# A change to a kernel

A Trainium2 kernel in raw Bass. Each change is traced through the code before it is run; then its result is given, and at the end why.

## The inputs

From the reference program:

~~~python
D_MODEL = 1024
BATCH = 1
SEQ = 128
DEPTH = 2
DEC_BATCH = 1
DEC_SEQ = 512
PAST_LEN = 128
GRID_W = 64
N_HEADS = 8
QK_NOPE = 64
QK_ROPE = 32
V_DIM = 64
Q_RANK = 384
KV_RANK = 256
ROPE_BASE = 10000.0
Q_BLOCK = 128
HY_WIDTH = 512
HY_ORDER = 2
HY_BANDS = 16
HY_EMB = 1 + 2 * HY_BANDS
HY_HIDDEN = 64
SHORT_K = 3
P_HEADS = 8
N_KEYS = 128
N_EXPERTS = N_KEYS * N_KEYS
KEY_DIM = 256
KEY_HALF = KEY_DIM // 2
P_TOPK = 16
TOK_BLOCK = 128
IN_COLS = Q_RANK + KV_RANK + QK_ROPE + (HY_ORDER + 1) * HY_WIDTH + 2 * D_MODEL
EPS = 1e-6
kernel_name = 'hybrid_mla_hyena_peer_diffusion_step'
_drawn_inputs = setup_inputs
def setup_inputs(seed: int = 0) -> dict:
    key = jax.random.key(seed)
    ks = iter(jax.random.split(key, 40))
    def nrm(shape, s):
        return jax.random.normal(next(ks), shape, jnp.float32) * s
    D = D_MODEL
    return {
        'x_prompt': nrm((BATCH, SEQ, D), 1.0),
        'x_sample': nrm((DEC_BATCH, DEC_SEQ, D), 1.0),
        'cache_ckv': nrm((DEC_BATCH, DEPTH, PAST_LEN, KV_RANK), 1.0),
        'cache_krope': nrm((DEC_BATCH, DEPTH, PAST_LEN, QK_ROPE), 1.0),
        'c': nrm((DEC_BATCH, D), 1.0),
        'c_ctx': nrm((D,), 1.0),
        'w_ada': nrm((DEPTH, D, 6 * D), 0.5 * D ** -0.5),
        'b_ada': nrm((DEPTH, 6 * D), 0.01),
        'norm_mix': 1.0 + nrm((DEPTH, D), 0.02),
        'norm_ffn': 1.0 + nrm((DEPTH, D), 0.02),
        'w_in': nrm((DEPTH, D, IN_COLS), D ** -0.5),
        'q_norm': 1.0 + nrm((DEPTH, Q_RANK), 0.02),
        'kv_norm': 1.0 + nrm((DEPTH, KV_RANK), 0.02),
        'w_uq': nrm((DEPTH, Q_RANK, N_HEADS * (QK_NOPE + QK_ROPE)), Q_RANK ** -0.5),
        'w_ukv': nrm((DEPTH, KV_RANK, N_HEADS * (QK_NOPE + V_DIM)), KV_RANK ** -0.5),
        'w_oa': nrm((DEPTH, N_HEADS * V_DIM, D), (N_HEADS * V_DIM) ** -0.5),
        'w_ob': nrm((DEPTH, HY_WIDTH, D), HY_WIDTH ** -0.5),
        'w_out': nrm((DEPTH, D, D), D ** -0.5),
        'hy_conv_w': nrm((DEPTH, SHORT_K, (HY_ORDER + 1) * HY_WIDTH), SHORT_K ** -0.5),
        'hy_conv_b': nrm((DEPTH, (HY_ORDER + 1) * HY_WIDTH), 0.01),
        'hy_w1': nrm((DEPTH, HY_EMB, HY_HIDDEN), HY_EMB ** -0.5),
        'hy_b1': nrm((DEPTH, HY_HIDDEN), 0.1),
        'hy_w2': nrm((DEPTH, HY_HIDDEN, HY_HIDDEN), HY_HIDDEN ** -0.5),
        'hy_b2': nrm((DEPTH, HY_HIDDEN), 0.1),
        'hy_w3': nrm((DEPTH, HY_HIDDEN, HY_ORDER * 2 * HY_WIDTH), 0.1 * HY_HIDDEN ** -0.5),
        'hy_decay': jax.random.uniform(next(ks), (DEPTH, HY_ORDER, 2, HY_WIDTH), jnp.float32, 1.0, 10.0),
        'hy_bias': nrm((DEPTH, HY_ORDER, HY_WIDTH), 0.1),
        'peer_wq': nrm((DEPTH, D, P_HEADS * KEY_DIM), D ** -0.5),
        'peer_keys': nrm((DEPTH, P_HEADS, 2, N_KEYS, KEY_HALF), KEY_HALF ** -0.5),
        'peer_u': nrm((DEPTH, N_EXPERTS, D), D ** -0.5),
        'peer_v': nrm((DEPTH, N_EXPERTS, D), P_HEADS ** -0.5),
        'final_norm': 1.0 + nrm((D,), 0.02),
    }
def setup_inputs(seed=0):
    import zlib
    import numpy as np
    out = dict(_drawn_inputs(seed))
    spreads = {}
    factors = {'cache_ckv': 5.988,
     'cache_krope': 8.0,
     'b_ada': 3.922,
     'norm_mix': 2.967,
     'norm_ffn': 4.453,
     'q_norm': 8.0,
     'kv_norm': 2.831,
     'hy_conv_b': 6.536,
     'final_norm': 2.899}
    for name, (base, spread) in spreads.items():
        noise = np.random.default_rng([zlib.crc32(name.encode()), seed]).standard_normal(out[name].shape)
        drawn = base * np.exp(spread * noise) if base else spread * noise
        out[name] = __import__('jax').numpy.asarray(drawn.astype(out[name].dtype))
    for name, factor in factors.items():
        out[name] = (out[name] * factor).astype(out[name].dtype)
    return out
~~~

## The kernel

This version passes the check below. Parts that the changes do not touch are left out, as marked.

~~~python
import math
from contextlib import ExitStack
from itertools import chain, islice
import concourse.bass as bass
import numpy as np
from concourse import mybir
D, KD = 1024, 8
DEPTH, SEQ, DEC_SEQ, PAST, GRID_W = 2, 128, 512, 128, 64
NH, NOPE, ROPE, VD, QR, KVR = 8, 64, 32, 64, 384, 256
HQ = NOPE + ROPE
HYW, HID, EMB, BANDS = 512, 64, 33, 16
PH, NK, TOPK = 8, 128, 16
NHP = 2 * PH
# ... lines 14 to 17 left out
TILES = (SEQ + DEC_SEQ) // 128
# ... lines 19 to 51 left out
class Group:
    def __init__(self, name):
        self.name, self.latent = name, name == "s"
        self.t0, self.nt, self.nk, self.gi = (1, 4, 5, 1) if self.latent else (0, 1, 1, 0)
# ... lines 56 to 63 left out
        if self.latent:
            self.o = dict(xn=0, cqraw=0, kvraw=1536, cqn=2688, ckvn=4224, qT=0, KT=4096, V=9216, prob=11776, probT=13056,
                          attn=14336, cqnT=9216, ckvT=11776, q_tm=13056, rope=14592,
# ... lines 67 to 69 left out
        else:
            self.o = dict(xn=0, cqraw=1024, kvraw=1408, cqn=1696, ckvn=2080, qT=3744, KT=4768, V=5792, prob=6304, probT=6560,
                          attn=6816, cqnT=2336, ckvT=2720, q_tm=2976, rope=0,
# ... lines 73 to 76 left out
    def lo(self, i):
        return i % 4 if self.latent else 2 + i % 3
# ... lines 79 to 88 left out
    def out_bank(self, q):
        return q % 8 if self.latent else 2 + q % 6
    def totals(self):
# ... lines 92 to 98 stand in the diff
            U_ps=2 * self.ny, ub=4 if self.latent else 0, uo=4 if self.latent else 0, Ym=4 if self.latent else 2, Yc=2 * self.ny,
            y_ps=8, y=8, mg_ps=32 - 3 * EARLY * self.latent, **{n: EARLY * self.latent for n in ("ea_th", "ea", "eb_ps", "eb_th")},
            ea_ps=2 * EARLY * self.latent, th=16 - 2 * EARLY * self.latent, mm=8, mg=8, dgr=4, row_ps=8, row=8, out_ps=4 * nt, r2=4 * nt, xadd=4 * nt,
            ss2=nt, h2=nt, tr2=8, hT2=8, **{n: NHP * len(self.parts) for n in ("qh_ps", "qh", "sc_ps", "sc")}, ctx=32 if self.latent else 0,
            state=0 if self.latent else 32)
    def pace(self):
        nt, k = self.nt, self.T / 512
        at = [20 * k] + [10] * nt + [15] + [8] * nt + [8, 10] + [4.5] * (NH * nt) + [10] + [8 * k + 2] * (6 if self.latent else 12)
# ... lines 107 to 113 left out
DENSE = [(layer, g) for layer in range(DEPTH) for g in GR]
ADA_FIRST = 9
ADA_PIECES = DEPTH * 24
def starts():
    out, at = [], {n: 0 for n in GR[0].totals()}
# ... lines 119 to 123 left out
START = starts()
def weight_loads():
    out = []
    for d, (layer, g) in enumerate(DENSE):
        nt = g.nt
        if d == 0:
            out += [((d, "ada", i), 2048, None, ("ada_ps", i + 1)) for i in range(ADA_FIRST)]
        at = START[d]
        def free(n, v, at=at):
            return n, at[n] + v
        out += [((d, "qc"), KD * QR, None, free("qkv_ps", 2 * nt)), ((d, "kvc"), KD * (KVR + ROPE), None, free("qkv_ps", 2 * nt)),
                ((d, "uq"), 3 * 768, None, free("q_ps", nt)), ((d, "ukv"), 2048, None, free("v_ps", nk_of(g)))]
# ... lines 136 to 148 left out
        else:
            out += hy + [((d, "dft"), 512, "hT", free("y_ps", 8))]
            out += [load for i in range(4) for load in gates[i]]
        out += [((d, "out", i), 2048, g.o["out3"] if g.latent and i == 3 else None, free("out_ps", 4 * (nt - 1) + i + 1)) for i in range(4)]
        out += [((d, "keys"), 2048, g.o["keys"], free("sc_ps", NHP * len(g.parts)))]
# ... lines 154 to 159 left out
    placed, held, at = {}, [], 0
# ... lines 161 to 177 left out
def by_vector(layer, m):
    beside_queries = FIRST_QUERY * TOKEN <= m < (FIRST_QUERY + NHP) * TOKEN
    beside_prompt = layer < DEPTH - 1 and PROMPT_FROM * TOKEN <= m < PROMPT_TO * TOKEN
    return 1 if (beside_queries or beside_prompt) and m % TOKEN == TOKEN - 1 else 0
def expert_slots():
    used, pe_n, dve_n, out, before, last = [0] * NB, 0, 0, {}, {}, {}
# ... lines 184 to 188 left out
    for layer in range(DEPTH):
        for n in range(SLOTS):
# ... lines 191 to 193 left out
            out["p", layer, n] = (n % QUAD, layer * QUADS + n // QUAD + 1, "acc", dve_n)
        for m in range(STEPS_S):
            own = HALF - by_vector(layer, m)
            for i in range(HALF):
# ... lines 198 to 201 left out
                out["s", layer, m * HALF + i] = (b, used[b], "v_pe", pe_n) if i < own else (b, used[b], "acc", dve_n)
# ... lines 203 to 206 left out
def spread(pace, first, steps, end):
    order, done, at, whole = [], 0, 0.0, sum(pace[first:]) * end
    for k, us in enumerate(pace):
        order.append("D")
# ... lines 211 to 216 left out
PIECES = 8
INLINE = {4: 0}
FILTER_PASSES = 2 * DEPTH
# ... lines 220 to 225 stand in the diff
    for k in range(len(GR[0].pace())):
        first.append("P")
        upto = min(more, -(-more * (k + 1) // MODULATION_BESIDE))
# ... lines 229 to 233 left out
    for layer in range(DEPTH):
        pace = GR[1].pace()
        wq = len(pace) - 2 * (NHP + 1)
# ... lines 237 to 241 left out
        at = [k for k, name in enumerate(order) if name == "D"]
        assert "E" not in order[at[wq + 4]:]
        order = order[:at[wq + 4] + 1]
        order += ["G"] + ["D"] * 4 + ["V", "R1"] + ["D"] * 4 + ["V", "V", "R1"] + ["D"] * 4 + ["V", "V", "R1", "D"]
        more = layer + 1 < DEPTH
        second, between = NHP, [f"R{j}" for j in (2, 3, 4) for _ in range(PIECES)]
        points, given, first, last = (len(GR[0].pace()) if more else 0), 0, TOKENS + 11, TOKENS_S - 10
        for m in range(5, TOKENS_S + 1):
            order.append("V")
            if second:
                order.append("D")
                second -= 1
            elif between and (more or m < TOKENS or m % 3 == 0):
# ... lines 255 to 269 left out
def dense_first(order):
    out, at, point = [], 0, -1
    for name in order:
        point += name == "P"
        if name == "D" and at or name == "P" and at and point not in BEHIND:
            out.insert(at, name)
            at += 1
        elif name == "V":
            at = len(out)
            out.append(name)
        else:
            out.append(name)
    return out
# ... lines 283 to 289 stand in the diff
    ctx = ExitStack()
    with ctx:
        def sb(name, words, dt=f32, parts=128):
            return ctx.enter_context(nc.sbuf_tensor("sb_" + name, [parts, words], dt))
        xflat = sb("x", TILES * D)
        x = xflat[:, :].rearrange("p (t d) -> p t d", d=D)
        hT = sb("hT", KD * 512)
        g2 = sb("g2", 2 * D)[:, :].rearrange("p (g d) -> p g d", g=2)
        ring = sb("ring", RING)
        gbufs = sb("gbufs", 4 * 2 * D)
        keep = sb("keep", 4096)
        h2p = sb("h2p", D)
        arena = sb("arena", ARENA)
        dgeflat = sb("dge", NB * 128)
        eacc = sb("eacc", D)[:, :]
        idx, idx_v = sb("idx", TILES * SLOTS, u32), sb("idx_v", SLOTS, u32)
        gwt = sb("gwt", TILES * SLOTS)
        ident, ones = sb("ident", 128), sb("ones", 128)
        cfm, cth = sb("cfm", 16), sb("cth", 16)
        mods = [sb(f"mod{i}", 96)[:, :].rearrange("p (c g) -> p c g", g=2) for i in range(DEPTH)]
        folds = [sb(f"fold{i}", 48)[:, :].rearrange("p (v c g) -> p v c g", v=3, g=2) for i in range(DEPTH)]
        lvec = sb("lvec", DEPTH * 64)[:, :].rearrange("p (l w) -> p l w", l=DEPTH)
# ... lines 312 to 315 left out
        negt = sb("negt", TILES)
# ... lines 317 to 320 left out
        st = sb("st", 64)
# ... lines 322 to 324 left out
        ps = ctx.enter_context(nc.psum_tensor("ps", [128, 8, 512], f32))
# ... lines 326 to 329 left out
        Z = {n: sem(n) for n in SHARED_SEMS}
        gath = [sem(f"gath{b}") for b in range(NB)]
        gath_u, gath_v = ([sem(f"gath_{half}{b}") for b in range(QUAD)] for half in "uv")
        S = {n: sem("g_" + n) for n in GROUP_SEMS}
        load_sem = [Z[f"load{i}"] for i in range(LOAD_SEMS)]
        def counted(d):
            def at(name, v):
                return S[name], START[d][name] + v
# ... lines 338 to 424 left out
        dge = dgeflat[:, :].rearrange("p (n m) -> p n m", m=128)
# ... lines 426 to 474 left out
        def _(sp):
# ... lines 476 to 503 left out
            for n, (key, words, fixed, _) in enumerate(LOADS):
# ... lines 505 to 509 left out
                if kind == "qc" and not g.latent:
                    if layer:
                        sp.wait_ge(S["dgr"], START[d - 1]["dgr"] + 4)
# ... lines 513 to 519 left out
                if d == 0 and kind == "ukv":
                    sp.dma_start(x[:, 1:TILES, :], I["x"][SEQ:SEQ + DEC_SEQ].rearrange("(t p) d -> p t d", p=128)).then_inc(Z["x_in"], 16)
                if kind == "uq" and g.latent:
                    sp.wait_ge(Z["arrived"], 4 * (layer + 1))
                    v = views["s"]
                    sp.dma_start(v.ckvn[:, 0, :], I["cache_ckv"][layer]).then_inc(S["ctx"], 16)
                    sp.dma_start(krp[:, 0, NOPE:HQ], I["cache_kr"][layer]).then_inc(S["ctx"], 16)
# ... lines 527 to 547 left out
                if kind == "uq" and not g.latent:
                    v = views["p"]
                    sp.wait_ge(*at("cn", 1))
                    sp.dma_start(O["ckv"][layer], v.ckvn[:, 0, :]).then_inc(S["state"], 16)
                    sp.dma_start(O["kr"][layer], krp[:, 0, NOPE:HQ]).then_inc(S["state"], 16)
# ... lines 553 to 560 left out
            sp.wait_ge(S["qh_ps"], START[-1]["qh_ps"] + 2 * NHP)
            sp.dma_start(hT[:, 0:D], I["final_norm"].partition_broadcast(128)).then_inc(final, 16)
            for t in range(TILES):
                sp.wait_ge(Z["y_done"], t + 1)
                sp.dma_start(O["y"][t * 128:t * 128 + 128, :], x[:, t, :]).then_inc(final, 16)
            sp.wait_ge(final, 16 * (TILES + 1))
        @block.tensor
        def _(pe):
# ... lines 569 to 609 left out
            def dense(d):
                layer, g = DENSE[d]
                s, v, at, nt, T = S, views[g.name], counted(d), g.nt, g.T
                if d == 0:
                    pe.wait_ge(Z["rest"], 16 * 5)
                pe.wait_ge(*at("xn", nt))
# ... lines 616 to 622 stand in the diff
                pe.wait_ge(*loaded((d, "kvc")))
                wq, wkv = weights((d, "qc"), QR), weights((d, "kvc"), KVR + ROPE)
                pe.wait_ge(*at("hT1", KD))
                for j in range(nt):
                    for i, (w, cn) in enumerate(((wq, QR), (wkv, KVR + ROPE))):
                        b = g.lo(2 * j + i)
                        claim(b, *at("ss_qkv", 2 * j + i + 1))
                        for k in range(KD):
                            m = pe.matmul(ps[:, b, 0:cn], v.hT[:, k, j * 128:j * 128 + 128], w[:, k, :], start=(k == 0), stop=(k == 7))
                        m.then_inc(s["qkv_ps"], 1)
                    yield
                for c in range(3):
                    claim(g.hi(c), *at("cT", c + 1))
                for j in range(nt):
                    pe.wait_ge(*at("cn", j + 1))
                    for c in range(3):
                        m = pe.transpose(ps[:, g.hi(c), j * 128:j * 128 + 128], v.cqn[:, j, c * 128:c * 128 + 128], ident[:, :])
                        if j == nt - 1:
                            m.then_inc(s["trc"], 1)
# ... lines 642 to 644 left out
                for q in range(g.ckv_banks):
                    claim(g.hi(n), *at("cT", n + 1))
                    for r in range(4 * q, min(4 * q + 4, 2 * g.nk)):
                        m = pe.transpose(ps[:, g.hi(n), (r % 4) * 128:(r % 4) * 128 + 128],
                                         v.ckvn[:, r % g.nk, (r // g.nk) * 128:(r // g.nk) * 128 + 128], ident[:, :])
                    m.then_inc(s["trc"], 1)
                    n += 1
                for q in range(g.kr_banks):
                    claim(g.hi(n), *at("cT", n + 1))
                    for r in range(4 * q, min(4 * q + 4, g.nk)):
                        m = pe.transpose(ps[0:HQ, g.hi(n), (r % 4) * 128:(r % 4) * 128 + 128], krp[:, r, :], ident[:, :])
                    m.then_inc(s["trc"], 1)
# ... lines 657 to 660 left out
                pe.wait_ge(*at("cT", 3))
                def q_proj(j):
                    for i in (0, 1):
                        b = g.lo(2 * (j % 2) + i)
                        claim(b, *at("q_tm", j + 1))
# ... lines 666 to 668 left out
                    m.then_inc(s["q_ps"], 1)
                def q_turn(j):
                    pe.wait_ge(*at("q_rope" if g.latent else "q_tm", j + 1))
                    for i in (0, 1):
                        b = g.hi(2 * j + i)
                        claim(b, *at("qT", 2 * j + i + 1))
                        for h in range(4):
                            m = pe.transpose(ps[0:HQ, b, h * 128:h * 128 + 128],
                                             v.q_tm[:, j % 2, (4 * i + h) * HQ:(4 * i + h + 1) * HQ], ident[:, :])
# ... lines 678 to 687 left out
                pe.wait_ge(*at("cT", 3 + g.ckv_banks))
# ... lines 689 to 709 left out
                pe.wait_ge(*at("cT", 3 + g.ckv_banks + g.kr_banks))
# ... lines 711 to 713 left out
                for i in range(N + 2):
                    if i < N:
                        j, h, b = i // NH, i % NH, g.score_bank(i)
                        claim(b, *at("prob", i + 1))
                        for c0 in range(0, g.TK, 512):
                            cn = min(512, g.TK - c0)
# ... lines 720 to 756 left out
                def short_convolution(blocks):
                    for i in blocks:
                        pe.wait_ge(*loaded((d, "hy", i)))
                        w = weights((d, "hy", i), 256)
                        for c in (0, 1):
# ... lines 762 to 767 left out
                            if c and i < 2 and not g.latent:
# ... lines 769 to 774 left out
                                pe.matmul(ps[0:HID, g.lo(i), 0:T], fw, src, start=True, stop=True).then_inc(s["f_ps"], 1)
# ... lines 776 to 988 left out
            def expert_step(group, layer):
# ... lines 990 to 996 left out
                for m in range(STEPS_S):
                    t, h = 1 + m // HALVES, m % HALVES
                    if h == 0 and t > 1:
                        pe.wait_ge(Z["acc_read"], layer * (TILES - 1) + t - 1)
                    own = HALF - by_vector(layer, m)
                    for i in range(own):
                        b, _, _, count = SLOT["s", layer, m * HALF + i]
                        pe.wait_ge(Z["diag"], count)
                        for c in (0, 1):
                            q = pe.matmul(ps[:, c, :], dge[:, b, :], gbuf[b][:, D + c * 512:D + c * 512 + 512],
                                          start=(h == 0 and i == 0), stop=(h == HALVES - 1 and i == own - 1), skip_group_check=True)
                        q.then_inc(Z["v_pe"], 1)
# ... lines 1009 to 1018 left out
        def _(act):
            act.wait_ge(setup, 16 * 2)
            act.activation(cth[:, :], cfm[:, :], ACT.Tanh, scale=0.5).then_inc(silu, 1)
            def modulation():
                for i in range(ADA_PIECES + 1):
                    b = ada_bank(i)
                    act.wait_ge(Z["ada_ps"], i + 1)
                    if i < ADA_PIECES:
                        m = act.activation(arow[:, i % 2, :], ps[:, b, 0:256], ACT.Copy)
                    if i:
                        layer, c0 = (i - 1) // 24, (i - 1) % 24 * 2
# ... lines 1030 to 1047 stand in the diff
                    act.activation(v.hT[:, c, 0:T], ps[:, g.lo(c), 0:T], ACT.Identity, scale=fold[:, 0, c, g.gi:g.gi + 1],
                                   bias=mod[:, c, g.gi:g.gi + 1]).then_inc(s["hT1"], 1)
                yield
                for j in range(nt):
                    for i, (dst, w, sq) in enumerate(((v.cqraw, QR, QR), (v.kvraw, KVR + ROPE, KVR))):
                        n = 2 * j + i
                        act.wait_ge(*at("qkv_ps", n + 1))
                        act.activation(dst[:, j, 0:w], ps[:, g.lo(n), 0:w], ACT.Copy).then_inc(s["qkv_raw"], 1)
                        if n:
                            act.wait_ge(*at("ss_qkv", n))
                        act.activation(v.cqn[:, j, 0:sq], ps[:, g.lo(n), 0:sq], ACT.Square, accum_out=st[:, 8 + 2 * j + i:9 + 2 * j + i]).then_inc(s["ss_qkv"], 1)
                    yield
                n = 0
                for c in range(3):
                    act.wait_ge(*at("trc", n + 1))
                    act.activation(v.cqnT[:, c, 0:T], ps[:, g.hi(n), 0:T], ACT.Copy).then_inc(s["cT"], 1)
                    n += 1
                for q in range(g.ckv_banks):
                    w = (min(4 * q + 4, 2 * g.nk) - 4 * q) * 128
                    act.wait_ge(*at("trc", n + 1))
                    act.activation(v.ckvT[:, q * 512:q * 512 + w], ps[:, g.hi(n), 0:w], ACT.Copy).then_inc(s["cT"], 1)
                    n += 1
                for q in range(g.kr_banks):
                    w = (min(4 * q + 4, g.nk) - 4 * q) * 128
                    act.wait_ge(*at("trc", n + 1))
                    src = ps[NOPE:HQ, g.hi(n):g.hi(n) + 1, 0:w].to_broadcast([ROPE, NH, w])
                    act.activation(v.KT[NOPE:HQ, :, q * 512:q * 512 + w], src, ACT.Copy).then_inc(s["cT"], 1)
# ... lines 1075 to 1081 left out
                for j in range(nt):
                    act.wait_ge(*at("q_ps", j + 1))
                    if j >= 2:
                        act.wait_ge(*at("trq", 2 * (j - 1)))
                    b = g.lo(2 * (j % 2))
                    act.activation(v.q_tm[:, j % 2, :].rearrange("p (v c) -> p v c", v=2), ps[:, b:b + 2, 0:QR], ACT.Copy,
                                   scale=HQ ** -0.5).then_inc(s["q_tm"], 1)
# ... lines 1089 to 1094 left out
                for i, (h0, nh, kt, n_kt) in enumerate(g.k_pieces):
                    act.wait_ge(*at("k_ps", i + 1))
                    w = nh * n_kt * 128
                    act.activation(v.KT[0:NOPE, h0:h0 + nh, kt * 128:(kt + n_kt) * 128],
                                   ps[0:NOPE, g.lo(i), 0:w].rearrange("p (h t) -> p h t", h=nh), ACT.Copy).then_inc(s["kT"], 1)
# ... lines 1100 to 1109 left out
                for i in range(nt * NH):
# ... lines 1111 to 1114 left out
                    act.activation(v.prob[:, i % 2, 0:g.TK], psf[:, b * 512:b * 512 + g.TK], ACT.Exp, bias=nmax[:, i % 4:i % 4 + 1],
                                   accum_out=ssum[:, i:i + 1]).then_inc(s["prob"], 1)
# ... lines 1117 to 1120 left out
                for j in range(nt):
                    act.wait_ge(*at("tra", j + 1))
                    act.activation(v.attnT[:, :, j * 128:j * 128 + 128], ps[:, g.lo(j), :].rearrange("p (c t) -> p c t", c=4), ACT.Copy).then_inc(s["aT"], 1)
# ... lines 1124 to 1147 left out
                for o in (0, 1):
# ... lines 1149 to 1158 left out
                    for j in range(nt):
                        act.wait_ge(*at("tru", o * nt + j + 1))
                        act.activation(v.u_tm[:, j, :], ps[:, g.lo(j), :], ACT.Copy).then_inc(s["u"], 1)
# ... lines 1162 to 1189 left out
                for c in range(KD):
                    for cp, q in products_at(g, c):
# ... lines 1192 to 1196 left out
                        elif cp >= 2:
# ... lines 1198 to 1205 left out
                for q in range(4 * nt):
                    if q % 4 == 3:
# ... lines 1208 to 1211 left out
                        act.activation(v.junk2, x[:, g.t0 + j, :], ACT.Square, accum_out=st[:, j:j + 1]).then_inc(s["ss2"], 1)
                    yield
                for c in range(KD):
                    act.wait_ge(*at("tr2", c + 1))
                    act.activation(v.hT[:, c, 0:T], ps[:, g.lo(c), 0:T], ACT.Copy).then_inc(s["hT2"], 1)
                yield
                for p, (j0, j1) in enumerate(g.parts):
                    w = (j1 - j0) * 128
                    for i in range(NHP + 1):
                        n = NHP * p + i
                        if i < NHP:
                            act.wait_ge(*at("qh_ps", n + 1))
                            if n >= 4:
                                act.wait_ge(*at("sc_ps", n - 3))
# ... lines 1226 to 1231 stand in the diff
                    if f % 2 == 0:
                        for i, dst in enumerate((Filters.f1T, Filters.f2T)):
                            act.wait_ge(Z["F_red"], f + i + 1)
# ... lines 1235 to 1255 left out
            def expert_step(group, layer):
                if group == "p":
                    for m in range(QUADS):
# ... lines 1259 to 1261 left out
                        act.wait_ge(Z["inner"], layer * QUADS + m + 1)
                        act.activation(dth[:, q:q + QUAD], din[:, q:q + QUAD], ACT.Tanh, scale=GELU_C).then_inc(Z["th_p"], 1)
# ... lines 1264 to 1269 left out
                def weights_of_step(m, q):
                    act.wait_ge(Z["ttr"], dots_before + HALF * (m + 1))
                    act.activation(dcube[:, q:q + 2], dots[:, q:q + 2], ACT.Square, scale=GELU_A ** 0.5 / GELU_C).then_inc(Z["sq"], 1)
                    act.wait_ge(Z["sq"], k0 + m + 1)
                    for i in (q, q + 1):
                        act.activation(dth[:, i:i + 1], dots[:, i:i + 1], ACT.Tanh, scale=dcube[:, i:i + 1], bias=dots[:, i:i + 1]).then_inc(Z["th_e"], 1)
                    act.wait_ge(Z["gated"], k0 + m + 1)
                    act.wait_ge(Z["th_e"], HALF * (k0 + m + 1))
                    for i in (q, q + 1):
# ... lines 1279 to 1285 stand in the diff
                for m in range(STEPS_S):
                    t, h = 1 + m // HALVES, m % HALVES
                    q = (m % GROUPS) * HALF
                    weights_of_step(m, q)
                    for i in range(HALF - by_vector(layer, m)):
                        if m >= GROUPS:
# ... lines 1292 to 1297 stand in the diff
                        squares(t - 1)
                    if m % TOKEN == TOKEN - 1:
                        yield
                if layer == DEPTH - 1:
                    squares(TILES - 1)
# ... lines 1303 to 1322 left out
        def _(dve):
# ... lines 1324 to 1328 left out
            def rsqrt(cols, n, to=32):
                u, y, t = st[:, cols:cols + n], st[:, to:to + n], st[:, 48:48 + n]
                link(dve.tensor_scalar(t.bitcast(i32), u.bitcast(i32), 1, None, ALU.logical_shift_right))
                link(dve.tensor_scalar(y.bitcast(i32), t.bitcast(i32), -1.0, 1597463007.0, ALU.mult, ALU.add))
                link(dve.tensor_scalar(u, u, -0.5, None, ALU.mult))
                for _ in range(3):
                    link(dve.tensor_tensor(t, y, y, ALU.mult))
                    link(dve.tensor_tensor(t, t, u, ALU.mult))
                    link(dve.scalar_tensor_tensor(out=y, in0=t, scalar=1.5, in1=y, op0=ALU.add, op1=ALU.mult))
            def mean(cols, n, width):
                link(dve.tensor_scalar(st[:, cols:cols + n], st[:, cols:cols + n], 1.0 / width, EPS, ALU.mult, ALU.add))
# ... lines 1340 to 1378 left out
            def spectra():
                for f in range(FILTER_PASSES):
                    layer, o = f // 2, f % 2
                    if o == 0:
                        for i in (0, 1):
# ... lines 1384 to 1386 left out
                            elif f:
# ... lines 1388 to 1401 left out
                    for n in range(4):
                        kc, r = n // 2, n % 2
                        dve.wait_ge(Z["F_Ko"], 4 * f + n + 1)
                        even, odd = ps[:, 0, :], Filters.K4[kc][:, 2 + r, :]
                        dve.tensor_tensor(Filters.K4[kc][:, r, :], even, odd, ALU.add)
# ... lines 1407 to 1421 stand in the diff
                k0 = g.nk - nt
                for j in range(nt):
                    yield
                    dve.wait_ge(*at("ss_qkv", 2 * j + 2))
                    mean(8 + 2 * j, 1, QR)
                    mean(9 + 2 * j, 1, KVR)
                    rsqrt(8 + 2 * j, 2, 32 + 2 * j)
                    dve.scalar_tensor_tensor(out=v.cqn[:, j, :], in0=v.cqraw[:, j, :], scalar=st[:, 32 + 2 * j:33 + 2 * j], in1=qn_row[:, :],
                                             op0=ALU.mult, op1=ALU.mult)
                    dve.scalar_tensor_tensor(out=v.ckvn[:, k0 + j, :], in0=v.kvraw[:, j, 0:KVR], scalar=st[:, 33 + 2 * j:34 + 2 * j],
# ... lines 1432 to 1434 left out
                    if g.latent:
# ... lines 1436 to 1440 left out
                        dve.tensor_tensor(dst, ta, tb, ALU.add).then_inc(s["cn"], 1)
                    else:
                        dve.tensor_copy(dst, kr).then_inc(s["cn"], 1)
                yield
                for j in range(nt):
                    if g.latent:
                        dve.wait_ge(*at("q_tm", j + 1))
                        dve.wait_ge(*(at("q_rope", j) if j else at("cn", nt)))
                        qv = v.q_tm[:, j % 2, :].rearrange("p (h c) -> p h c", c=HQ)
# ... lines 1450 to 1477 left out
                def sine_argument(i):
# ... lines 1479 to 1481 left out
                    reduced(v.ftmp[0:HID], ps[0:HID, g.lo(i), 0:T], fb[:, i:i + 1]).then_inc(s["f_red"], 1)
                def windowed(o, part):
                    for i in part:
# ... lines 1485 to 1489 left out
                        dve.tensor_tensor(v.wh[:, i % g.wb, :], ps[:, g.lo(i), :], v.win[:, i % 2, :], ALU.mult).then_inc(s["wh"], 1)
# ... lines 1491 to 1605 left out
                def second_norm(j):
                    dve.wait_ge(*at("ss2", j + 1))
                    mean(j, 1, D)
                    rsqrt(j, 1, 32 + j)
                    link(dve.scalar_tensor_tensor(out=v.xn2, in0=x[:, g.t0 + j, :], scalar=st[:, 32 + j:33 + j], in1=v.rows[:, 1, :],
# ... lines 1611 to 1628 left out
                def best_sixteen(p, i):
                    j0, j1 = g.parts[p]
                    tiles, n = range(j0, j1), NHP * p + i + 1
# ... lines 1632 to 1646 left out
                        m = dve.max_index(i16[j].bitcast(u32)[:, i, 8:16], s16[j][:, i, 8:16], scr[:, j, :])
                    link(m)
                for p in range(len(g.parts)):
# ... lines 1650 to 1655 stand in the diff
            def candidates(s16, i16, mem, heads):
                cand, cidx, i16f = mem["cand"], mem["cidx"], mem["i16f"]
                link(dve.tensor_copy(i16f, i16.bitcast(u32)))
# ... lines 1659 to 1751 left out
            def dot(group, layer, n, q, h2):
                b, used, _, _ = SLOT[group, layer, n]
                dve.wait_ge((gath_u if group == "p" else gath)[b], 16 * used)
                dve.tensor_tensor_reduce(gbuf[b][:, 0:D], gbuf[b][:, 0:D], h2, GELU_C if group == "s" else 1.0, 0.0, ALU.mult, ALU.add,
                                         dots[:, q:q + 1]).then_inc(Z["ttr"], 1)
                dotted[0] += 1
            def gelu_argument(q, n, gates):
                dv, cube, inn, dg = (t[:, q:q + n] for t in (dots, dcube, din, dgate))
                dve.wait_ge(Z["ttr"], dotted[0])
                dve.scalar_tensor_tensor(out=cube, in0=dv, scalar=GELU_A, in1=dv, op0=ALU.mult, op1=ALU.mult).then_inc(Z["p_small"], 1)
                smalls[0] += 1
                dve.wait_ge(Z["p_small"], smalls[0])
                dve.scalar_tensor_tensor(out=inn, in0=cube, scalar=1.0, in1=dv, op0=ALU.add, op1=ALU.mult).then_inc(Z["inner"], 1)
                dve.tensor_tensor(dg, dv, gates, ALU.mult).then_inc(Z["p_small"], 1)
                smalls[0] += 1
            def add_value(group, layer, n, q, first):
# ... lines 1768 to 1770 left out
                if added[0]:
                    dve.wait_ge(Z["acc"], added[0])
                if first:
                    m = dve.tensor_scalar(eacc, gbuf[b][:, D:2 * D], dw[:, q:q + 1], None, ALU.mult)
                else:
                    m = dve.scalar_tensor_tensor(out=eacc, in0=gbuf[b][:, D:2 * D], scalar=dw[:, q:q + 1], in1=eacc, op0=ALU.mult, op1=ALU.add)
                m.then_inc(Z["acc"], 1)
                added[0] += 1
            def expert_step(group, layer):
                if group == "p":
                    smalls_of = {}
                    def finish_quad(m):
                        q = QUAD * (m % 2)
                        dve.wait_ge(Z["th_p"], layer * QUADS + m + 1)
                        dve.wait_ge(Z["p_small"], smalls_of[m])
# ... lines 1786 to 1806 left out
                    dve.wait_ge(Z["acc"], added[0])
                    link(dve.tensor_tensor(eacc, eacc, g2[:, 0, :], ALU.mult))
                    m = dve.tensor_tensor(x[:, 0, :], x[:, 0, :], eacc, ALU.add)
                    m.then_inc(Z["x_done"] if layer == DEPTH - 1 else Z["px"], 1)
# ... lines 1811 to 1813 left out
                def add_experts(t):
                    dve.wait_ge(Z["v_pe"], SLOT["s", layer, of_tile(layer, t, "v_pe")[-1]][3])
                    total = ps[:, 0:2, :].rearrange("p b n -> p (b n)")
                    if of_tile(layer, t, "acc"):
                        dve.wait_ge(Z["acc"], added[0])
                        dve.tensor_tensor(eacc, total, eacc, ALU.add).then_inc(Z["acc_read"], 1)
                        dve.wait_ge(Z["acc_read"], layer * (TILES - 1) + t)
                        link(dve.tensor_tensor(eacc, eacc, g2[:, 1, :], ALU.mult))
                    else:
# ... lines 1823 to 1830 stand in the diff
                    mean(t, 1, D)
                    rsqrt(t, 1, 32 + t)
                    dve.scalar_tensor_tensor(out=x[:, t, :], in0=x[:, t, :], scalar=st[:, 32 + t:33 + t], in1=hT[:, 0:D],
                                             op0=ALU.mult, op1=ALU.mult).then_inc(Z["y_done"], 1)
                def add_kept(m):
                    own, q = HALF - by_vector(layer, m), (m % GROUPS) * HALF
                    if own < HALF:
                        dve.wait_ge(Z["w_ready"], HALF * (k0 + m + 1))
                    for i in range(own, HALF):
                        add_value("s", layer, m * HALF + i, q + i, m * HALF + i == of_tile(layer, 1 + m // HALVES, "acc")[0])
                for m in range(STEPS_S):
# ... lines 1842 to 1845 left out
                    dve.wait_ge(Z["ttr"], dotted[0])
                    dve.tensor_tensor(dgate[:, q:q + HALF], dots[:, q:q + HALF], gwt[:, t * SLOTS + h * HALF:t * SLOTS + h * HALF + HALF],
                                      ALU.mult).then_inc(Z["gated"], 1)
# ... lines 1849 to 1852 left out
                    if layer == DEPTH - 1 and t > 1 and h == 3:
# ... lines 1854 to 1859 left out
                add_experts(TILES - 1)
                if layer == DEPTH - 1:
                    finish_tile(TILES - 1)
# ... lines 1863 to 1868 left out
            dve.tensor_reduce(sel[:, :], ident[:, :].rearrange("p (j m) -> p m j", j=4)[:, 0:2, :], AX.X, ALU.add).then_inc(silu, 1)
# ... lines 1870 to 1873 left out
        def _(pool):
            def dense(d):
                layer, g = DENSE[d]
                s, v, at, nt, T = S, views[g.name], counted(d), g.nt, g.T
# ... lines 1878 to 1970 left out
            def gather_half(layer, n, value):
# ... lines 1972 to 1976 left out
                elif before is not None and value:
                    pool.wait_ge(Z["acc"], SLOT[before][3])
                elif before is not None:
                    pool.wait_ge(Z["ttr"], layer * (STEPS_S * HALF + SLOTS) + n - QUAD + 1)
# ... lines 1981 to 1983 left out
            def gather(layer, n):
# ... lines 1985 to 1989 left out
                if n == 4:
                    pool.wait_ge(S["h2"], START[2 * layer + 1]["h2"] + 4)
# ... lines 1992 to 2025 left out
            def ada_load(n):
                if n >= 3:
                    pool.wait_ge(Z["ada_ps"], ADA_FIRST + n - 2)
                for part, dst in enumerate(ada_halves[n % 3]):
                    pool.dma_start(dst, I["w_ada"][(ADA_FIRST + n) // 24, (ADA_FIRST + n) % 24, :, part * D:part * D + D]).then_inc(Z[f"lada{n % 3}"], 16)
# ... lines 2031 to 2108 left out
    I = {k[3:]: nc.dram_tensor(k, a.shape, mybir.dt.from_np(a.dtype), kind="ExternalInput").ap()
         for k, a in arr.items()}
# ... lines 2111 to 2117 left out
~~~

## The check

Each version is built for the chip and then run in the instruction-level simulator with its race detector on. The run must end, and the outputs must be finite and agree with the reference within bounds. A version can fail by a data race, a semaphore race, a deadlock, NaN or inf, wrong values, a read of memory that it has not written, or a refusal by the build. The simulator fills memory that was never written with NaN and refuses most reads of bytes that still belong to an earlier tile.

## Change 1, to the kernel above

~~~diff
--- before.py
+++ after.py
@@ -92,7 +92,7 @@
         nt, nk, kp, N = self.nt, self.nk, len(self.k_pieces), self.nt * NH
         nc = 3 + self.ckv_banks + self.kr_banks
         return dict(
-            ss1=nt, xn=nt, tr1=8, hT1=8, qkv_ps=2 * nt, qkv_raw=2 * nt, ss_qkv=2 * nt, cn=nt, trc=nc, cT=nc, q_ps=nt, q_tm=nt,
+            ss1=0 if self.latent else nt, xn=nt, tr1=8, hT1=8, qkv_ps=2 * nt, qkv_raw=2 * nt, ss_qkv=2 * nt, cn=nt, trc=nc, cT=nc, q_ps=nt, q_tm=nt,
             q_rope=nt if self.latent else 0, trq=2 * nt, qT=2 * nt, k_ps=kp, kT=kp, v_ps=nk, v=nk, s_ps=N, smax=N, prob=N,
             trp=N, pT=N, o_ps=N, attn=nt, tra=nt, aT=nt, hyc_ps=12, hyc_mid=12, hyc=12, tru=2 * nt, u=2 * nt,
             **({} if self.latent else dict(f_ps=2, f_red=2, f=2, h_ps=4, win=4, wh=4, sd=2, K_ps=4, K=4, bias0=2)),
@@ -220,6 +220,7 @@
 MODULATION_BESIDE = 53
 FILTER_POINTS = 3 * DEPTH + 9 * FILTER_PASSES
 PAIR_HEADS = 2
+SQUARES, SQUARES_AT = 2560, NHP - 6
 MERGED_BY_VECTOR = 7
 def phases():
     first, done, more = ["P"] * ADA_FIRST, 0, ADA_PIECES + 1 - ADA_FIRST
@@ -283,7 +284,7 @@
 GROUP_SEMS = list(GR[0].totals())
 SHARED_SEMS = """ada_ps arow mod chain lvec lrow lfil lada0 lada1 lada2 x_in ldec0 ldec1 lw3 lkeys arrived top ge gw gw1 top1 ge1 px
  F_in F_w3 F_decay F_ps F_red F_f F_h F_win F_wh F_bias F_sd F_K F_Ko F_Kd spill0 spill1 rest
- load0 load1 load2 load3 load4 load5 v_pe ttr p_small inner th_p sq th_e gated w_ready diag acc acc_read x_done fsq y_done""".split()
+ load0 load1 load2 load3 load4 load5 v_pe ttr p_small inner th_p sq th_e gated w_ready diag acc acc_read x_done row_sq fsq y_done""".split()
 def build(nc, I, O):
     f32, u32, i32 = mybir.dt.float32, mybir.dt.uint32, mybir.dt.int32
     ALU, ACT, AX = mybir.AluOpType, mybir.ActivationFunctionType, mybir.AxisListType
@@ -616,7 +617,11 @@
                 for c in range(KD):
                     claim(g.lo(c), *at("hT1", c + 1))
                     for j in range(nt):
-                        m = pe.transpose(ps[:, g.lo(c), j * 128:j * 128 + 128], v.xn[:, j, c * 128:c * 128 + 128], ident[:, :])
+                        to = ps[:, g.lo(c), j * 128:j * 128 + 128]
+                        if g.latent:
+                            m = pe.matmul(to, x[:, g.t0 + j, c * 128:c * 128 + 128], dge[:, j, :], start=True, stop=True)
+                        else:
+                            m = pe.transpose(to, v.xn[:, j, c * 128:c * 128 + 128], ident[:, :])
                     m.then_inc(s["tr1"], 1)
                 yield
                 pe.wait_ge(*loaded((d, "qc")))
@@ -1030,18 +1035,24 @@
                         m = act.activation(mods[layer][:, c0:c0 + 2, :], ps[:, b, 256:260].rearrange("p (c g) -> p c g", g=2), ACT.Copy)
                     m.then_inc(Z["arow"], 1)
                     yield
+            def square_of_row(layer, t):
+                if layer:
+                    act.wait_ge(Z["x_done"], t)
+                if t > 1:
+                    act.wait_ge(Z["row_sq"], (TILES - 1) * layer + t - 1)
+                act.activation(hT[:, SQUARES:SQUARES + D], x[:, t, :], ACT.Square, accum_out=st[:, 3 + t:4 + t]).then_inc(Z["row_sq"], 1)
             def dense(d):
                 layer, g = DENSE[d]
                 s, v, at, nt, T = S, views[g.name], counted(d), g.nt, g.T
                 mod, fold = mods[layer], folds[layer]
                 if d == 0:
                     act.wait_ge(Z["rest"], 16 * 5)
-                if d == 1:
-                    act.wait_ge(Z["x_in"], 16)
                 if not g.latent and layer:
                     act.wait_ge(Z["px"], layer)
-                for j in range(nt):
-                    act.activation(v.xn[:, j, :], x[:, g.t0 + j, :], ACT.Square, accum_out=st[:, j:j + 1]).then_inc(s["ss1"], 1)
+                if not g.latent:
+                    act.activation(v.xn[:, 0, :], x[:, 0, :], ACT.Square, accum_out=st[:, 0:1]).then_inc(s["ss1"], 1)
+                elif layer:
+                    square_of_row(layer, nt)
                 act.wait_ge(Z["mod"], 9 if layer else 2)
                 for c in range(KD):
                     act.wait_ge(*at("tr1", c + 1))
@@ -1226,6 +1237,10 @@
                             act.activation(v.qh[:, i % 4, 0:w], ps[:, 4 + i % 2, 0:w], ACT.Copy).then_inc(s["qh"], 1)
                         if g.latent and p == 0 and i - 1 in INLINE:
                             pair_weights(layer, INLINE[i - 1])
+                        if d == 0 and SQUARES_AT <= i < SQUARES_AT + TILES - 1:
+                            if i == SQUARES_AT:
+                                act.wait_ge(Z["x_in"], 16)
+                            square_of_row(0, i - SQUARES_AT + 1)
                         yield
             def spectra():
                 for f in range(FILTER_PASSES):
@@ -1279,7 +1294,7 @@
                         act.activation(dw[:, i:i + 1], dth[:, i:i + 1], ACT.Identity, scale=dgate[:, i:i + 1], bias=dgate[:, i:i + 1]).then_inc(Z["w_ready"], 1)
                     act.wait_ge(Z["w_ready"], HALF * (k0 + m + 1))
                 def squares(t):
-                    act.wait_ge(Z["x_done"], t + 1)
+                    act.wait_ge(Z["x_done"], TILES - 1 + t + 1)
                     if t:
                         act.wait_ge(Z["fsq"], t)
                     act.activation(hT[:, D:2 * D], x[:, t, :], ACT.Square, accum_out=st[:, t:t + 1]).then_inc(Z["fsq"], 1)
@@ -1292,6 +1307,8 @@
                             kept = min(i, HALF - by_vector(layer, m - GROUPS) - 1)
                             act.wait_ge(Z["v_pe"], SLOT["s", layer, (m - GROUPS) * HALF + kept][3])
                         act.activation(dge[:, q + i, :], ident[:, :], ACT.Copy, scale=dw[:, q + i:q + i + 1]).then_inc(Z["diag"], 1)
+                    if t > 1 and h == 2 and layer < DEPTH - 1:
+                        square_of_row(layer + 1, t - 1)
                     if layer == DEPTH - 1 and t > 1 and h == 2:
                         if t == 2:
                             squares(0)
@@ -1407,15 +1424,24 @@
                         first, second = (even, odd) if r == 0 else (odd, even)
                         dve.tensor_tensor(odd, first, second, ALU.subtract).then_inc(Z["F_Kd"], 1)
                         yield
+            def roots_of_rows():
+                mean(4, TILES - 1, D)
+                rsqrt(4, TILES - 1, 36)
             def dense(d):
                 layer, g = DENSE[d]
                 s, v, at, nt, T = S, views[g.name], counted(d), g.nt, g.T
                 mod, fold = mods[layer], folds[layer]
-                dve.wait_ge(*at("ss1", nt))
-                mean(0, nt, D)
-                rsqrt(0, nt)
-                for j in range(nt):
-                    dve.tensor_scalar(v.xn[:, j, :], x[:, g.t0 + j, :], st[:, 32 + j:33 + j], None, ALU.mult).then_inc(s["xn"], 1)
+                if g.latent:
+                    if layer:
+                        dve.wait_ge(Z["row_sq"], (TILES - 1) * (layer + 1))
+                        roots_of_rows()
+                    for j in range(nt):
+                        dve.tensor_scalar(dge[:, j, :], ident[:, :], st[:, 36 + j:37 + j], None, ALU.mult).then_inc(s["xn"], 1)
+                else:
+                    dve.wait_ge(*at("ss1", nt))
+                    mean(0, 1, D)
+                    rsqrt(0, 1)
+                    dve.tensor_scalar(v.xn[:, 0, :], x[:, 0, :], st[:, 32:33], None, ALU.mult).then_inc(s["xn"], 1)
                 yield
                 dve.wait_ge(Z["lrow"], 48 * (layer + 1))
                 dve.wait_ge(Z["rest"], 16 * 5)
@@ -1650,6 +1676,9 @@
                     for i in range(NHP + 1):
                         if i >= 1:
                             best_sixteen(p, i - 1)
+                        if d == 0 and i == NHP:
+                            dve.wait_ge(Z["row_sq"], TILES - 1)
+                            roots_of_rows()
                         if g.latent and p == 0 and i in INLINE:
                             route_heads(layer, INLINE[i])
                         yield
@@ -1823,8 +1852,7 @@
                         dve.tensor_tensor(eacc, total, g2[:, 1, :], ALU.mult).then_inc(Z["acc_read"], 1)
                         dve.wait_ge(Z["acc_read"], layer * (TILES - 1) + t)
                     m = dve.tensor_tensor(x[:, t, :], x[:, t, :], eacc, ALU.add)
-                    if layer == DEPTH - 1:
-                        m.then_inc(Z["x_done"], 1)
+                    m.then_inc(Z["x_done"], 1)
                 def finish_tile(t):
                     dve.wait_ge(final, 16)
                     dve.wait_ge(Z["fsq"], t + 1)
~~~

### Trace

**Step 1, the hunks.**
- `totals`: latent `ss1` becomes 0.
- Constants: `SQUARES, SQUARES_AT = 2560, NHP - 6`, that is 2560 and 10.
- `SHARED_SEMS`: adds `row_sq`.
- PE dense: latent first turn becomes a matmul of `x` with `dge[:, j, :]` into bank `g.lo(c)`.
- ACT: adds `square_of_row`, writing `hT[2560:3584]` and `st[3+t]`. The latent squares loop and the d == 1 `x_in` wait go.
- ACT query loop: four squares at d == 0.
- ACT `squares`: wait raised by 4.
- ACT expert step: `square_of_row(layer + 1, t - 1)` at `h == 2`.
- DVE: adds `roots_of_rows`. Latent dense writes diagonals to `dge`.
- DVE query loop: roots at d == 0, i == 16.
- `add_experts`: `x_done` incremented in every layer.

**Step 2, `ss1` totals.** TILES is 5, and the latent group has nt = 4. Does any latent wait on `ss1` remain? The DVE wait `at("ss1", nt)` now sits in the prompt branch, where one square gives one increment. `START` is formed from the same totals, so d = 2 expects 1 + 1 = 2, after one increment in d = 0 and one in d = 2. The printed lines agree. `GROUP_SEMS` still holds the name.

**Step 3, `x_done` by number.** Layer 0 latent tiles 1 to 4 give values 1 to 4. Prompt experts of layer 1 give 5 through `m.then_inc(Z["x_done"] if layer == DEPTH - 1 ...)`. Layer 1 tiles 1 to 4 give 6 to 9. `squares(t)` waits for 4 + t + 1: 5 for t = 0, 7 for t = 2, 9 for t = 4. Could the prompt's increment come before tile 4 of layer 0? Both are issued by DVE, whose queue is strict FIFO, and the layer loop in `phases` puts layer 1 prompt experts after layer 0's `V` entries. The values hold. Layer 0 prompt experts increment `px`, so nothing extra arrives.

**Step 4, `row_sq` by number.** d == 0: i = 10, 11, 12, 13 call t = 1..4, with waits none, 1, 2, 3. Values end at 4. Layer 0 experts at t = 2, 3, 4 with h == 2 call `square_of_row(1, 1..3)`: `x_done` waits 1, 2, 3, and `row_sq` waits none, 5, 6. Dense d = 3 calls row 4: `x_done` 4 and `row_sq` 7, then value 8. DVE waits 4 at d = 0 and 4 * 2 = 8 at d = 3. All match.

**Step 5, deadlock.** At d == 0 DVE waits in i == 16, after `best_sixteen(0, 15)`. ACT's squares at i = 10..13 need only `x_in` and themselves. The x load is issued by SP at the d == 0 `ukv` load, before the query stage. No cycle appears. In layer 0 experts ACT waits for `add_experts(t - 1)` at h == 2. The call's line is left out, but the last layer already has `squares(t - 1)` at the same h on the same `x_done`, with `finish_tile` at h == 3. The extra wait in layer 0 asks for the same event. In d = 3, `add_experts(TILES - 1)` precedes DVE's latent dense, so row 4 becomes available before DVE blocks on 8.

**Step 6, statistics columns.** Squares write `st[4..7]`. Roots go to `st[36..39]`, with scratch 48..51. Who else writes 36..39 before use? Prompt dense uses outputs 32 and 33, and the second norm uses 32. Latent `rsqrt(8 + 2 * j, 2, 32 + 2 * j)` reaches 36 at j = 2, but after the diagonals of the same dense, behind DVE's `ss_qkv` wait. In layer 1 the roots are recomputed. For cols 4..7 while layer 0 experts and d = 2 interleave: d = 2 writes columns 0, 8 and 9. `finish_tile` reuses column 4 only after layer 1's roots. Disjoint in the printed lines.

**Step 7, the mathematics and operands.** A matmul gives lhsT.T @ rhs. `x[:, tile, 128 features]` transposed times diag(root) gives features by tokens, scaled per token: what transposing `xn` gave. Both are fp32 SBUF operands of 128 partitions, and the output is fp32, 128 of 512 columns. Each of four matmuls in a bank has start=True, stop=True. The PSUM page says start clears bits, not data, and none accumulates later, so earlier columns survive.

**Step 8, `dge` hazards.** In d = 3, DVE overwrites slots 0..3 that PE read in layer 0 experts. `add_experts(4)` on DVE waited for `v_pe` at the tile's last count, and PE had waited for `diag`. Both old accesses are ordered. After d = 3, ACT writes `dge` for steps m < GROUPS without a `v_pe` wait. ACT has already waited `tr1` up to 8, after PE's last diagonal read. In d = 1 the prompt experts' printed route goes through `acc` on DVE, not `dge`. Whether `dgeflat` has another view is left out.

**Step 9, `x` hazards.** Removing the d == 1 `x_in` wait: ACT waits for 16 at d == 0, then row squares raise `row_sq`. DVE waits for it, then `xn` orders PE. In layer 1 DVE wrote x and `xn` follows the last row's `row_sq` wait. Later writes to x come after the dense chain that depends on `tr1`. Ordered.

**Step 10, the scratch `hT[2560:3584]`.** Is it live at d == 0, i = 10? PE then reads prompt `v.hT`. If that view had stride 512, chunk 5 would start at 2560. The view line is left out, but the non-latent load list places `((d, "dft"), 512, "hT", ...)` inside the same tensor, which points to a packed prompt hT of 1024 words plus other areas.
In layer 0 experts the first use is t = 2, h = 2. `weights_of_step` treats q and q + 1, so HALF is 2, HALVES 64, and m = 66. Latent second-part queries take 16 entries from m = 5 to 20 in `phases`, and R2 must precede tile 2, so they finish first. ACT waited each `qh_ps`, which orders PE's reads of latent hT before the write. Whether modulation or filter buffers lie there is left out.

**Step 11, WAW of the scratch.** Row 1 of layer 1 has no `row_sq` wait. Is layer 0's row 4 square finished? DVE waited `row_sq` 4, then raised `xn`, PE raised `tr1`, and ACT waited on it in d = 1. Closed transitively.

**Step 12, weighing.** Counts, columns, the diagonal product and the PE/ACT/DVE orders all agree. The riskiest new access is the ACT square into `hT[2560:3584]`. For the latent reads it is closed by `act.wait_ge(*at("qh_ps", n + 1))`. For the prompt it rests on a packed layout that the unprinted lines hold. A data race there, or on an alias of `dgeflat`, would be the next possibility. The forecast is a pass.

Verdict before the run: it passes the check (chance of passing: 77 in 100).

### Result

The version passed the check.

## Why change 1 passed

A near version failed with a data race:

~~~text
RaceCondition: Single-core race (core 0)
WRITE(sb_st) without proper synchronization with prior op READ(sb_st) which is DVE instruction #2483, but this WRITE is only synchronized with DVE instructions through #2474.
Prior Instruction I-23312 : DVE TensorTensor wait:S[k_chain]>=583 out=[dt.float32@sb_st_set+48:[[64, 128], [1, 1]]] in=[dt.float32@sb_st_set+48:[[64, 128], [1, 1]], dt.float32@sb_st_set:[[64, 128], [1, 1]]] op=AluOpType.mult  update:S[k_chain]++1
[cut]
~~~

From that version to this one (the hunks that bear on the fault; 2 others are left out):

~~~diff
--- before.py
+++ after.py
@@ -93,5 +93,5 @@
         nc = 3 + self.ckv_banks + self.kr_banks
         return dict(
-            ss1=nt, xn=nt, tr1=8, hT1=8, qkv_ps=2 * nt, qkv_raw=2 * nt, ss_qkv=2 * nt, cn=nt, trc=nc, cT=nc, q_ps=nt, q_tm=nt,
+            ss1=0 if self.latent else nt, xn=nt, tr1=8, hT1=8, qkv_ps=2 * nt, qkv_raw=2 * nt, ss_qkv=2 * nt, cn=nt, trc=nc, cT=nc, q_ps=nt, q_tm=nt,
             q_rope=nt if self.latent else 0, trq=2 * nt, qT=2 * nt, k_ps=kp, kT=kp, v_ps=nk, v=nk, s_ps=N, smax=N, prob=N,
             trp=N, pT=N, o_ps=N, attn=nt, tra=nt, aT=nt, hyc_ps=12, hyc_mid=12, hyc=12, tru=2 * nt, u=2 * nt,
@@ -285,5 +285,5 @@
 SHARED_SEMS = """ada_ps arow mod chain lvec lrow lfil lada0 lada1 lada2 x_in ldec0 ldec1 lw3 lkeys arrived top ge gw gw1 top1 ge1 px
  F_in F_w3 F_decay F_ps F_red F_f F_h F_win F_wh F_bias F_sd F_K F_Ko F_Kd spill0 spill1 rest
- load0 load1 load2 load3 load4 load5 v_pe ttr p_small inner th_p sq th_e gated w_ready diag acc acc_read x_done fsq y_done""".split()
+ load0 load1 load2 load3 load4 load5 v_pe ttr p_small inner th_p sq th_e gated w_ready diag acc acc_read x_done row_sq fsq y_done""".split()
 def build(nc, I, O):
     f32, u32, i32 = mybir.dt.float32, mybir.dt.uint32, mybir.dt.int32
@@ -1039,7 +1039,7 @@
                 if layer:
                     act.wait_ge(Z["x_done"], t)
-                    if t > 1:
-                        act.wait_ge(S["ss1"], START[2 * layer + 1]["ss1"] + t - 1)
-                act.activation(hT[:, SQUARES:SQUARES + D], x[:, t, :], ACT.Square, accum_out=st[:, 3 + t:4 + t]).then_inc(S["ss1"], 1)
+                if t > 1:
+                    act.wait_ge(Z["row_sq"], (TILES - 1) * layer + t - 1)
+                act.activation(hT[:, SQUARES:SQUARES + D], x[:, t, :], ACT.Square, accum_out=st[:, 3 + t:4 + t]).then_inc(Z["row_sq"], 1)
             def dense(d):
                 layer, g = DENSE[d]
@@ -1436,5 +1434,5 @@
                 if g.latent:
                     if layer:
-                        dve.wait_ge(*at("ss1", nt))
+                        dve.wait_ge(Z["row_sq"], (TILES - 1) * (layer + 1))
                         roots_of_rows()
                     for j in range(nt):
~~~

The fragile place is the count behind the prompt's wait `dve.wait_ge(*at("ss1", nt))` in d = 2. Layer 1's rows 1 to 3 are squared inside layer 0's expert steps, while d = 2 is interleaved with them.

In the near version those rows also raised `S["ss1"]`, and the latent total was still 4. `START[2]["ss1"]` was then 1 + 4 = 5, so d = 2 waited for 6. The first row square of layer 1 could supply that sixth increment in place of the prompt's own square. DVE would then run `rsqrt(0, 1)` early.

The message fits. Its read takes one column at `sb_st_set+48` and one at `sb_st_set`, which is `link(dve.tensor_tensor(t, t, u, ALU.mult))` on column 0. The writer is cut. It is likely ACT's late prompt Square, with `accum_out=st[:, 0:1]`.

Here `ss1=0 if self.latent else nt` makes the d = 2 wait 2, and only prompt squares raise `ss1`. Row squares raise `Z["row_sq"]`, for which DVE waits at 4 and 8. Neither kind of square can now fill a threshold meant for the other.

The deciding rule comes from the code's counting: a threshold proves an event only if no increment that may land before that event can fill it. The message shows the resulting unordered access.

On a chip. No chip run of this version is shown, and a pass in the simulator leaves that open.

The trace in hindsight. Steps 2 and 4 decided it: `ss1` reaches 1, then 2, and `row_sq` reaches 4, then 8. Both recount correctly. Step 6 saw the interleaving with d = 2 and checked columns, but no step asked whether shared increments could meet the prompt's wait, the fault that the separate semaphore prevents.

Step 10 guessed at the packed prompt `hT` and at "R2 must precede tile 2". Steps 3, 5 and 8 also leaned on lines left out: the rest of `phases`, the `add_experts` call and other views of `dgeflat`. The pass settles these doubts for the simulator's run only.

To carry over. When work for a later pass is moved beside another pass, check that its increments cannot fill a threshold that the other pass waits for on the same semaphore; recount every base value if the increments move to a semaphore of their own.
